# FFN down projection: one weight piece per Strassen-Winograd sum, a deeper weight look-ahead, and program-order scheduling of ScalarE and VectorE during the down steps

A Trainium2 kernel in Tile, reviewed for correctness before it was run.

## The reference

~~~python
import math
import jax, jax.numpy as jnp
from jax import lax
import numpy as np
D_MODEL = 1024
BATCH = 1
SEQ = 512
DEPTH = 2
CHUNK = 64
Q_BLOCK = 128
N_MIXERS = 2
MEM_LEN = 256
MEM_WIDTH = D_MODEL // 4
MEM_HEADS = 4
MEM_HEAD_DIM = MEM_WIDTH // MEM_HEADS
TOKEN_WIDTH = D_MODEL - MEM_WIDTH
MIX_WIDTH = TOKEN_WIDTH + MEM_WIDTH
DIFF_HEAD_DIM = 64
DIFF_HEADS = TOKEN_WIDTH // (2 * DIFF_HEAD_DIM)
DIFF_PROJ = 3 * TOKEN_WIDTH + MEM_WIDTH
GLA_HEADS = 4
GLA_V_DIM = TOKEN_WIDTH // GLA_HEADS
GLA_K_DIM = GLA_V_DIM // 2
GLA_GATE_RANK = 16
GLA_GATE_TAU = 16.0
GLA_PROJ = 2 * GLA_HEADS * GLA_K_DIM + 2 * TOKEN_WIDTH + GLA_GATE_RANK + MEM_WIDTH
REL_BUCKETS = 32
REL_MAX_DIST = 128
D_FF = ((8 * D_MODEL // 3 + 127) // 128) * 128
CONV_WIDTH = 3
EPS = 1e-6
N_DIFF_LAYERS = (DEPTH + N_MIXERS - 1) // N_MIXERS
N_GLA_LAYERS = DEPTH // N_MIXERS
kernel_name = 'hybrid_diffattn_gla_memxattn_convffn'
def rms_norm(x, g):
    xf = x.astype(jnp.float32)
    y = xf * lax.rsqrt(jnp.mean(xf * xf, axis=-1, keepdims=True) + EPS)
    return (y * g.astype(jnp.float32)).astype(x.dtype)
def t5_bucket(rel):
    half = REL_BUCKETS // 2
    max_exact = half // 2
    ret = jnp.where(rel > 0, half, 0)
    n = jnp.abs(rel)
    nf = jnp.maximum(n, 1).astype(jnp.float32)
    large = max_exact + (jnp.log(nf / max_exact) / math.log(REL_MAX_DIST / max_exact)
                         * (half - max_exact)).astype(jnp.int32)
    large = jnp.minimum(large, half - 1)
    return ret + jnp.where(n < max_exact, n, large)
def diff_attention(q, k, v, qk_norm_g, lam_vecs, out_norm_g, rel_bias, lam_init):
    B, S = q.shape[0], q.shape[1]
    H, d = DIFF_HEADS, DIFF_HEAD_DIM
    nb = S // Q_BLOCK
    q = rms_norm(q, qk_norm_g[0]) * (d ** -0.5)
    k = rms_norm(k, qk_norm_g[1])
    q = q.transpose(0, 2, 3, 1, 4)
    k = k.transpose(0, 2, 3, 1, 4)
    v = v.transpose(0, 2, 1, 3)
    lv = lam_vecs.astype(jnp.float32)
    lam = jnp.exp(jnp.sum(lv[0] * lv[1])) - jnp.exp(jnp.sum(lv[2] * lv[3])) + lam_init
    table = rel_bias.astype(jnp.float32)
    key_pos = jnp.arange(S)
    key_chunk = key_pos // CHUNK
    q_blocks = jnp.moveaxis(q.reshape(B, H, 2, nb, Q_BLOCK, d), 3, 0)
    def attend_block(args):
        qb, b_idx = args
        q_pos = b_idx * Q_BLOCK + jnp.arange(Q_BLOCK)
        logits = jnp.einsum('bhmqd,bhmkd->bhmqk', qb, k).astype(jnp.float32)
        bias = table[t5_bucket(key_pos[None, :] - q_pos[:, None])]
        logits = logits + jnp.transpose(bias, (2, 0, 1))[None, :, None]
        visible = key_chunk[None, :] <= (q_pos // CHUNK)[:, None]
        logits = jnp.where(visible, logits, -jnp.inf)
        p = jax.nn.softmax(logits, axis=-1)
        w = p[:, :, 0] - lam * p[:, :, 1]
        return jnp.einsum('bhqk,bhkv->bhqv', w.astype(v.dtype), v)
    o = lax.map(attend_block, (q_blocks, jnp.arange(nb)))
    o = o.transpose(1, 0, 3, 2, 4).reshape(B, S, H, 2 * d)
    o = rms_norm(o, out_norm_g) * (1.0 - lam_init)
    return o.reshape(B, S, H * 2 * d)
def gla_attention(q, k, v, r, gate_low, gate_w, gate_b, out_norm_g):
    B, S = q.shape[0], q.shape[1]
    H, dk, dv = GLA_HEADS, GLA_K_DIM, GLA_V_DIM
    nc = S // CHUNK
    f32 = jnp.float32
    log_a = jax.nn.log_sigmoid((gate_low @ gate_w + gate_b).astype(f32)) / GLA_GATE_TAU
    def to_chunks(t, dim):
        return t.astype(f32).reshape(B, nc, CHUNK, H, dim).transpose(0, 3, 1, 2, 4)
    qc = to_chunks(q, dk) * (dk ** -0.5)
    kc = to_chunks(k, dk)
    vc = to_chunks(v, dv)
    g = jnp.cumsum(to_chunks(log_a, dk), axis=3)
    g_end = g[:, :, :, -1:, :]
    eg, ieg = jnp.exp(g), jnp.exp(-g)
    a_past = jnp.einsum('bhnqd,bhnkd->bhnqk', qc * eg, kc * ieg)
    a_future = jnp.einsum('bhnqd,bhnkd->bhnqk', qc * ieg, kc * eg)
    t_idx = jnp.arange(CHUNK)
    scores = jnp.where(t_idx[None, :] <= t_idx[:, None], a_past, a_future)
    intra = jnp.einsum('bhnqk,bhnkv->bhnqv', scores, vc)
    kv = jnp.einsum('bhnkd,bhnkv->bhndv', kc * jnp.exp(g_end - g), vc)
    decay = jnp.exp(g_end[:, :, :, 0, :])
    def step(state, inp):
        kv_n, dec_n = inp
        return dec_n[..., None] * state + kv_n, state
    _, s_prev = lax.scan(step, jnp.zeros((B, H, dk, dv), f32),
                         (jnp.moveaxis(kv, 2, 0), jnp.moveaxis(decay, 2, 0)))
    inter = jnp.einsum('bhnqd,nbhdv->bhnqv', qc * eg, s_prev)
    o = (intra + inter).transpose(0, 2, 3, 1, 4).reshape(B, S, H, dv)
    o = rms_norm(o, out_norm_g).reshape(B, S, H * dv)
    return (o * jax.nn.silu(r.astype(f32))).astype(r.dtype)
def memory_cross_attention(q, mem, mem_norm_g, w_kv, qk_norm_g):
    B, S = q.shape[0], q.shape[1]
    M = mem.shape[1]
    q = q.reshape(B, S, MEM_HEADS, MEM_HEAD_DIM)
    kv = rms_norm(mem, mem_norm_g) @ w_kv
    k, v = jnp.split(kv, 2, axis=-1)
    k = k.reshape(B, M, MEM_HEADS, MEM_HEAD_DIM)
    v = v.reshape(B, M, MEM_HEADS, MEM_HEAD_DIM)
    q = rms_norm(q, qk_norm_g[0]) * (MEM_HEAD_DIM ** -0.5)
    k = rms_norm(k, qk_norm_g[1])
    logits = jnp.einsum('bqhd,bkhd->bhqk', q, k).astype(jnp.float32)
    p = jax.nn.softmax(logits, axis=-1)
    o = jnp.einsum('bhqk,bkhd->bqhd', p.astype(v.dtype), v)
    return o.reshape(B, S, MEM_WIDTH)
def conv_ffn(h, w_up, conv_w, conv_b, w_down):
    u = h @ w_up
    c = lax.conv_general_dilated(u, conv_w[:, None, :].astype(u.dtype), window_strides=(1,),
                                 padding=[(CONV_WIDTH - 1, 0)],
                                 dimension_numbers=('NWC', 'WIO', 'NWC'),
                                 feature_group_count=u.shape[-1]) + conv_b
    a, g = jnp.split(c, 2, axis=-1)
    return (jax.nn.silu(g) * a) @ w_down
def setup_inputs(seed: int = 0) -> dict:
    key = jax.random.key(seed)
    ks = jax.random.split(key, 21)
    f32 = jnp.float32
    def nrm(k, shape, scale):
        return jax.random.normal(k, shape, f32) * scale
    def gain(k, shape):
        return 1.0 + 0.05 * jax.random.normal(k, shape, f32)
    return {
        'x': nrm(ks[0], (BATCH, SEQ, D_MODEL), 1.0),
        'mem': nrm(ks[1], (BATCH, MEM_LEN, D_MODEL), 1.0),
        'rel_bias': nrm(ks[2], (REL_BUCKETS, DIFF_HEADS), 0.5),
        'attn_norm': gain(ks[3], (DEPTH, D_MODEL)),
        'ffn_norm': gain(ks[4], (DEPTH, D_MODEL)),
        'mem_norm': gain(ks[5], (DEPTH, D_MODEL)),
        'w_in_diff': nrm(ks[6], (N_DIFF_LAYERS, D_MODEL, DIFF_PROJ), D_MODEL ** -0.5),
        'diff_qk_norm': gain(ks[7], (N_DIFF_LAYERS, 2, DIFF_HEAD_DIM)),
        'diff_lambda': nrm(ks[8], (N_DIFF_LAYERS, 4, DIFF_HEAD_DIM), 0.1),
        'diff_out_norm': gain(ks[9], (N_DIFF_LAYERS, 2 * DIFF_HEAD_DIM)),
        'w_in_gla': nrm(ks[10], (N_GLA_LAYERS, D_MODEL, GLA_PROJ), D_MODEL ** -0.5),
        'gla_gate_w': nrm(ks[11], (N_GLA_LAYERS, GLA_GATE_RANK, GLA_HEADS * GLA_K_DIM), GLA_GATE_RANK ** -0.5),
        'gla_gate_b': nrm(ks[12], (N_GLA_LAYERS, GLA_HEADS * GLA_K_DIM), 0.1),
        'gla_out_norm': gain(ks[13], (N_GLA_LAYERS, GLA_V_DIM)),
        'w_mem_kv': nrm(ks[14], (DEPTH, D_MODEL, 2 * MEM_WIDTH), D_MODEL ** -0.5),
        'mem_qk_norm': gain(ks[15], (DEPTH, 2, MEM_HEAD_DIM)),
        'w_out': nrm(ks[16], (DEPTH, MIX_WIDTH, D_MODEL), MIX_WIDTH ** -0.5),
        'w_up': nrm(ks[17], (DEPTH, D_MODEL, 2 * D_FF), D_MODEL ** -0.5),
        'conv_w': nrm(ks[18], (DEPTH, CONV_WIDTH, 2 * D_FF), CONV_WIDTH ** -0.5),
        'conv_b': nrm(ks[19], (DEPTH, 2 * D_FF), 0.02),
        'w_down': nrm(ks[20], (DEPTH, D_FF, D_MODEL), D_FF ** -0.5),
    }
def reference(x, mem, rel_bias, attn_norm, ffn_norm, mem_norm, w_in_diff, diff_qk_norm,
              diff_lambda, diff_out_norm, w_in_gla, gla_gate_w, gla_gate_b, gla_out_norm,
              w_mem_kv, mem_qk_norm, w_out, w_up, conv_w, conv_b, w_down):
    B, S = x.shape[0], x.shape[1]
    tw = TOKEN_WIDTH
    for i in range(DEPTH):
        h = rms_norm(x, attn_norm[i])
        j = i // N_MIXERS
        if i % N_MIXERS == 0:
            proj = h @ w_in_diff[j]
            q = proj[..., :tw].reshape(B, S, DIFF_HEADS, 2, DIFF_HEAD_DIM)
            k = proj[..., tw:2 * tw].reshape(B, S, DIFF_HEADS, 2, DIFF_HEAD_DIM)
            v = proj[..., 2 * tw:3 * tw].reshape(B, S, DIFF_HEADS, 2 * DIFF_HEAD_DIM)
            mem_q = proj[..., 3 * tw:]
            lam_init = 0.8 - 0.6 * math.exp(-0.3 * i)
            mix = diff_attention(q, k, v, diff_qk_norm[j], diff_lambda[j], diff_out_norm[j],
                                 rel_bias, lam_init)
        else:
            proj = h @ w_in_gla[j]
            kw = GLA_HEADS * GLA_K_DIM
            q = proj[..., :kw]
            k = proj[..., kw:2 * kw]
            v = proj[..., 2 * kw:2 * kw + tw]
            r = proj[..., 2 * kw + tw:2 * kw + 2 * tw]
            gate_low = proj[..., 2 * kw + 2 * tw:2 * kw + 2 * tw + GLA_GATE_RANK]
            mem_q = proj[..., 2 * kw + 2 * tw + GLA_GATE_RANK:]
            mix = gla_attention(q, k, v, r, gate_low, gla_gate_w[j], gla_gate_b[j], gla_out_norm[j])
        cross = memory_cross_attention(mem_q, mem, mem_norm[i], w_mem_kv[i], mem_qk_norm[i])
        x = x + jnp.concatenate([mix.astype(x.dtype), cross.astype(x.dtype)], axis=-1) @ w_out[i]
        h = rms_norm(x, ffn_norm[i])
        x = x + conv_ffn(h, w_up[i], conv_w[i], conv_b[i], w_down[i])
    return x
_drawn_inputs = setup_inputs
def setup_inputs(seed=0):
    import zlib
    import numpy as np
    out = dict(_drawn_inputs(seed))
    spreads = {}
    factors = {'mem_norm': 8.0,
     'gla_gate_b': 3.493,
     'gla_out_norm': 12.316,
     'mem_qk_norm': 8.0,
     'conv_b': 2.956}
    for name, (base, spread) in spreads.items():
        noise = np.random.default_rng([zlib.crc32(name.encode()), seed]).standard_normal(out[name].shape)
        drawn = base * np.exp(spread * noise) if base else spread * noise
        out[name] = __import__('jax').numpy.asarray(drawn.astype(out[name].dtype))
    for name, factor in factors.items():
        out[name] = (out[name] * factor).astype(out[name].dtype)
    return out
~~~

## The kernel before

This version passed the check below.

Parts that the change does not touch are left out, as marked.

~~~python
import math
from bisect import bisect
from collections import deque
from contextlib import ExitStack
from itertools import cycle
import concourse.bass as bass
import concourse.tile as tile
from concourse import mybir
from concourse._compat import with_exitstack
F32 = mybir.dt.float32
F32R = mybir.dt.float32r
I32 = mybir.dt.int32
AF = mybir.ActivationFunctionType
ALU = mybir.AluOpType
AX = mybir.AxisListType
PSUM = bass.MemoryType.PSUM
DRAM = bass.MemoryType.DRAM
D = 1024
S = 512
KT = D // 128
NB = S // 128
MEM = 256
DFF = 2816
NJ = 2 * DFF // 128
EPS = 1e-6
LAM_INIT = 0.8 - 0.6 * math.exp(-0.3 * 0)
WTILE = 1024
GROUPS = (3, 4, 4)
XS = 36
WB = 5
RAWS = 6
STEPS, FILL = (8, 14, 20, 26), (3.2, 2.5, 1.2, 0.8, 1.3)
K8 = tuple(range(KT))
C4 = tuple(range(4))
PASS = ([[(c, (0, 1, 2)) for c in C4], [(c, (3, 6, 7, 4, 5)) for c in C4]],
        [[(c, (0, 1, 2, 6, 7)) for c in (0, 1, 2)] + [(3, (0, 1, 2))],
         [(c, (3, 4, 5)) for c in (0, 1, 2)] + [(3, (6, 7, 3, 4, 5))]])
def _ffn():
    steps, q = [], 0
    for i, nq in enumerate(GROUPS):
        steps += [("up", t) for t in range(2 * q + (i > 0), 2 * (q + nq) + (i + 1 < len(GROUPS)))]
        steps.append(("down", i))
        q += nq
    return steps
def _pieces():
    plan = []
    def piece(key, name, i, ks, *ranges):
        plan.append((key, name, i, ks, ranges))
    for l in range(2):
        if l == 0:
            w = "w_in_diff"
            piece(("qk", 0), w, 0, K8, (0, 256), (768, 1024))
            piece(("vm", 0), w, 0, K8, (1536, 1792), (2304, 2560))
            piece(("qk", 1), w, 0, K8, (256, 512), (1024, 1280))
            piece(("kv", 0), "w_mem_kv", 0, K8, (0, 512))
            piece(("v", 1), w, 0, K8, (1792, 2304))
            piece(("qk", 2), w, 0, K8, (512, 768), (1280, 1536))
            piece(("kv", 1), "w_mem_kv", 1, K8, (0, 512))
        else:
            w = "w_in_gla"
            piece(("gm", 1), w, 0, K8, (2304, 2576))
            for c in range(5):
                piece(("g", c), w, 0, K8, (512 * c, min(512 * c + 512, 2304)))
        for i, part in enumerate(PASS[l]):
            for c, ks in part:
                piece(("o", l, i, c), "w_out", l, ks, (256 * c, 256 * c + 256))
        base = 0
        for what, i in _ffn():
            if what == "up":
                for h in range(2):
                    f = DFF * h + 128 * i
                    piece(("u", l, i, h), "w_up", l, K8, (f, f + 128))
            else:
                for c in range(2):
                    piece(("dn", l, i, c), "w_down", l, GROUPS[i], (512 * c, 512 * c + 512))
    return plan
def _blocks():
    out = []
    for key, name, i, ks, ranges in _pieces():
        w = sum(b - a for a, b in ranges)
        if key[0] == "dn":
            base, (f, _) = sum(GROUPS[:key[2]]), ranges[0]
            ks = [tuple(2 * q + j for q in range(base, base + ks)) for j in range(2)]
            out.append([(name, i, ks[j], ((f + 256 * h, f + 256 * h + 256),), 256)
                        for h, j in ((0, 0), (1, 0), (1, 1), (0, 1))])
            continue
        step = WTILE // w
        out.append([(name, i, ks[j:j + step], ranges, w) for j in range(0, len(ks), step)])
    return out
class Filler:
    def __init__(self):
        self.q = deque()
        self.credit = 0.0
    def add(self, cost, fn):
        self.q.append((cost, fn))
    def mark(self, name):
        self.q.append((0.0, name))
    def _pop(self):
        cost, fn = self.q.popleft()
        if isinstance(fn, str):
            return fn
        fn()
        self.credit -= cost
        return None
    def fill(self, us):
        self.credit = min(self.credit, 0.0) + us
        while self.q and (self.credit > 0 or isinstance(self.q[0][1], str)):
            self._pop()
    def need(self, name):
        if any(fn == name for _, fn in self.q):
            credit = self.credit
            while self._pop() != name:
                pass
            self.credit = credit
    def flush(self):
        while self.q:
            self._pop()
        self.credit = 0.0
@with_exitstack
def trunk(ctx, tc, head_d, x_t, mem_t, wpack, cols_a_d, cols_d, conv_d, gate_d, rel_bias, diff_lambda, consts, onehot, out):
    nc = tc.nc
    mm = nc.tensor.matmul
    V, A, G = nc.vector, nc.scalar, nc.gpsimd
    perm = ctx.enter_context(tc.tile_pool(name="perm", bufs=1))
    xs = ctx.enter_context(tc.tile_pool(name="xs", bufs=1))
    wp = ctx.enter_context(tc.tile_pool(name="wp", bufs=2))
    cp = ctx.enter_context(tc.tile_pool(name="cp", bufs=4))
    ps = ctx.enter_context(tc.tile_pool(name="ps", bufs=2, space=PSUM))
    dr = ctx.enter_context(tc.tile_pool(name="dr", bufs=1, space=DRAM))
    ctx.enter_context(tc.manual_schedule(engines={mybir.EngineType.PE}))
    def bank(tag):
        return ps.tile([128, 512], F32, name=f"ps_{tag}", tag=tag)
    def xtile():
        return xs.tile([128, S], F32, name="xt", tag="xs", bufs=XS)
    def split_tiles(pool=None, tag="xs", bufs=XS):
        pool = pool or xs
        return (pool.tile([128, S], F32R, name=tag + "h", tag=tag, bufs=bufs),
                pool.tile([128, S], F32R, name=tag + "l", tag=tag, bufs=bufs))
    def small(name, bufs=None):
        return cp.tile([128, 16], F32, name=name, tag=name, bufs=bufs)
    def blk(b, w=128):
        return slice(w * b, w * b + w)
    C = perm.tile([128, 768], F32, name="C")
    ident, U, BEU = C[:, 0:128], C[:, 128:256], C[:, 256:384]
    MP, MF = C[:, 384:512].bitcast(I32), C[:, 512:640].bitcast(I32)
    ones = C[:, 640:768]
    eps = perm.tile([128, 1], F32, name="eps")
# ... lines 148 to 157 left out
    def rsqrt(src, n, inv, on_dve=False, y=None):
        v, t = small("rs_v")[:, :n], small("rs_t")[:, :n]
        y = small("rs_y")[:, :n] if y is None else y
        V.tensor_scalar(v, src, inv, EPS, op0=ALU.mult, op1=ALU.add)
        if on_dve:
            V.tensor_scalar(t.bitcast(I32), v.bitcast(I32), 1, None, op0=ALU.logical_shift_right)
            V.tensor_scalar(y.bitcast(I32), t.bitcast(I32), -1.0, 1597463007.0, op0=ALU.mult, op1=ALU.add)
            newton(v, y, t)
            newton(v, y, t)
        else:
            A.activation(y, src, AF.Ln, scale=inv, bias=eps)
            A.activation(y, y, AF.Exp, scale=-0.5)
        newton(v, y, t)
        return y
    plan, blocks, made = _pieces(), _blocks(), []
    at = [0]
    def split_weights(c, raw, hi, lo, pin=False):
        ins = A.copy(hi[:, c], raw[:, c])
        if pin:
            tc.keep_in_program_order(ins)
        V.tensor_sub(lo[:, c], raw[:, c], hi[:, c].bitcast(F32))
    def raw_tile():
        return wp.tile([128, WTILE], F32, name="raw", tag="raw", bufs=RAWS)
    def load_raw(raw, n):
        nc.sync.dma_start(raw[:, :n], wpack[at[0], :, :n])
        at[0] += 1
        return raw
    def make_sums(todo, c):
        n = len(todo[0][2]) * 256
        r11, r21, r22, r12 = (load_raw(raw_tile(), n) for _ in range(4))
        s1, s2 = raw_tile(), raw_tile()
        G.tensor_add(s1[:, :n], r21[:, :n], r22[:, :n])
        G.tensor_sub(s2[:, :n], s1[:, :n], r11[:, :n])
        parts = {}
        def give(name, raw):
            hi, lo = (wp.tile([128, WTILE], F32R, name=t, tag=t, bufs=WB) for t in ("whi", "wlo"))
            split_weights(slice(0, n), raw, hi, lo)
            parts[name] = hi, lo
        give("a11", r11)
        G.tensor_sub(r21[:, :n], r11[:, :n], r21[:, :n])
        give("s1", s1)
        if c == 0:
            give("a12", r12)
        give("s2", s2)
        if c == 1:
            give("a12", r12)
        G.tensor_sub(r12[:, :n], r12[:, :n], s2[:, :n])
        if c == 0:
            give("s4", r12)
        give("s3", r21)
        if c == 1:
            give("s4", r12)
        give("a22", r22)
        return parts
    def make_piece(raws=None, between=None):
        key = plan[len(made)][0]
        if key[0] == "dn":
            made.append(make_sums(blocks[len(made)], key[3]))
            return
        parts = []
        for i, (_, _, kk, _, w) in enumerate(blocks[len(made)]):
            n = len(kk)
            raw = load_raw(raw_tile(), n * w) if raws is None else raws[i]
            hi, lo = (wp.tile([128, WTILE], F32R, name=t, tag=t, bufs=WB) for t in ("whi", "wlo"))
            if between is not None and i == 3:
                between()
            split_weights(slice(0, n * w), raw, hi, lo, len(made) == 2)
            parts += [(hi[:, blk(j, w)], lo[:, blk(j, w)]) for j in range(n)]
        made.append(parts)
    used = [0]
    def weights(key):
        i = used[0]
        assert plan[i][0] == key, (plan[i][0], key)
        while len(made) < min(i + (4 if key[0] == "u" else 2), len(plan)):
            make_piece()
        used[0] += 1
        parts, made[i] = made[i], None
        return parts
    def split(hi, lo, src, gain):
        A.activation(hi, src, AF.Copy, scale=gain)
        V.scalar_tensor_tensor(lo, src, gain, hi.bitcast(F32), op0=ALU.mult, op1=ALU.subtract)
    F = Filler()
    def gemm(sh, sl, nb, key, w, evac, hook=None):
        got, open_ = [], {}
        def unit(b, k0, k1):
            if not got:
                got.extend(weights(key))
            if k0 == 0:
                open_[b] = bank("mm")[:, :w]
            p = open_[b]
            for k in range(k0, k1):
                hi, lo = got[k]
                mm(p, sh[k][:, blk(b)], hi, start=k == 0, stop=False)
                mm(p, sh[k][:, blk(b)], lo, start=False, stop=False)
                mm(p, sl[k][:, blk(b)], hi, start=False, stop=k == KT - 1)
            if k1 == KT:
                if hook is not None and b == 0:
                    hook()
                evac(b, open_.pop(b))
        for b in range(nb):
            for k in range(0, KT, 2):
                F.add(6 * w / 2370.0, lambda b=b, k=k: unit(b, k, k + 2))
    def product(p, parts, n, pairs, ids=None):
        ids = range(len(parts)) if ids is None else ids
        first, last = (ids[0], ids[-1]) if len(ids) == len(parts) else (0, len(parts) - 1)
        for i in ids:
            (hi, lo), (bh, bl) = parts[i], pairs[i]
            mm(p, hi[:, blk(n)], bh, start=i == first, stop=False)
            mm(p, hi[:, blk(n)], bl, start=False, stop=False)
            mm(p, lo[:, blk(n)], bh, start=False, stop=i == last)
    xT = [None] * KT
    xh, xl = [None] * KT, [None] * KT
    xres = dr.tile([KT, 128, S], F32, name="xres")
    bias_d = dr.tile([6, 640], F32, name="bias_d")
    cols_a = perm.tile([128, 32], F32, name="cols_a")
    cols = perm.tile([128, 26], F32, name="cols")
    cv = [perm.tile([128, 4, NJ], F32, name=f"cv{l}") for l in range(2)]
    gw = perm.tile([96, 384], F32, name="gw")
    nlam = perm.tile([128, 1], F32, name="nlam")
    kmT = [perm.tile([128, 2, MEM], F32, name=f"kmT{l}") for l in range(2)]
    vm = [perm.tile([128, 2, MEM], F32, name=f"vm{l}") for l in range(2)]
    r_x = perm.tile([128, 3, 4], F32, name="r_x")
    r_mem = perm.tile([128, 2], F32, name="r_mem")
    def col(i, t=cols):
        return t[:, i:i + 1]
    c_attn = lambda l, k: col(8 * l + k, cols_a)
    c_mem = lambda l, k: col(16 + 8 * l + k, cols_a)
    c_ffn = lambda l, k: col(8 * l + k)
    c_dq, c_dk = col(16), col(17)
    c_mq = lambda l: col(18 + 2 * l)
    c_mk = lambda l: col(19 + 2 * l)
    c_do = col(22)
    c_go = lambda t: col(23 + t)
    def group_norm(pool, y, nb, ng, d, on_dve=False):
        ss = small("ss")
# ... lines 293 to 299 left out
    def bias_rows(rb, oh, bs):
        for c in (slice(0, 512), slice(512, 640)):
            n = c.stop - c.start
            p = bank("lg")
# ... lines 304 to 315 left out
    def squares(src, acc):
        sq = xtile()
        A.activation(sq, src, AF.Square)
        if acc[0] is not None:
            V.tensor_add(sq, sq, acc[0])
        acc[0] = sq
    def token_rsqrt(tag, sq, nb, y, on_dve=False):
        p = bank(tag)
        for b in range(nb):
            mm(p[:, b:b + 1], sq[:, blk(b)], ones[:, 0:1], start=True, stop=True)
        return rsqrt(p[:, :nb], nb, 1.0 / D, on_dve, y=y)
    def small_vectors():
        for c in (c_dq, c_mq(0), c_mq(1)):
# ... lines 329 to 333 left out
    E = mybir.EngineType
    load = nc.sync.dma_start
    with tc.tile_pool(name="ini", bufs=1) as ip, tc.manual_schedule(engines={E.Activation, E.DVE, E.Pool, E.SP}):
        idle = ip.tile([128, 512], F32, name="idle")
        rb = ip.tile([32, 6], F32, name="rb")
        oh = ip.tile([32, 640], F32, name="oh")
# ... lines 340 to 345 left out
        raws = [ip.tile([128, WTILE], F32, name=f"raw{i}") for i in range(4)]
        A.dma_start(raws[0][:, blk(0, S)], wpack[0, :, blk(0, S)])
        head = ip.tile([128, 32 + S], F32, name="head")
        for c in (slice(0, 32 + S // 2), slice(32 + S // 2, 32 + S)):
            load(head[:, c], head_d[:, c])
        xT[0] = head[:, 32:]
# ... lines 352 to 359 left out
        load(oh, onehot)
        second = [load_raw(raw_tile(), WTILE) for _ in range(3)]
        load(cols, cols_d)
        load(lv, diff_lambda[0].rearrange("a b -> (a b)").partition_broadcast(128))
        parts, acc, split_w = [], [None], [None]
        made.append(parts)
        def operands(k):
            if k % 2 == 0:
                split_w[0] = [wp.tile([128, WTILE], F32R, name=n, tag=n, bufs=WB) for n in ("whi", "wlo")]
            c = blk(k % 2, S)
            hi, lo = split_w[0]
            xh[k], xl[k] = split_tiles()
            if k == 0:
                V.tensor_copy(hi[:, c], raws[0][:, c])
                V.tensor_sub(lo[:, c], raws[0][:, c], hi[:, c].bitcast(F32))
                for t in (blk(0, S // 2), blk(1, S // 2)):
                    split(xh[0][:, t], xl[0][:, t], xT[0][:, t], col(0, head))
            else:
                split(xh[k], xl[k], xT[k], col(k, head))
                split_weights(c, raws[k // 2], hi, lo)
            parts.append((hi[:, c], lo[:, c]))
            squares(xT[k], acc)
        operands(0)
        for k in range(KT):
            if k + 1 < KT:
                operands(k + 1)
            if k == 0:
                second.append(load_raw(raws[0], WTILE))
            if k == 4:
                bias_rows(rb, oh, bs)
            if k == KT - 2:
                make_piece(second, lambda: token_rsqrt("lg", acc[0], NB, r_x[:, 0]))
                weights(("qk", 0))
                small_vectors()
                for c in range(2):
                    load(bias_d[:, 512 * c:min(512 * c + 512, 640)], bs[c])
            hi, lo = parts[k]
            terms = (xh[k], hi), (xh[k], lo), (xl[k], hi)
            todo = [(b, i) for b in range(NB) for i in range(3)]
            for b, i in sorted(todo, key=lambda bi: bi[1]) if k == 0 else todo:
                xp, w = terms[i]
                mm(first[b], xp[:, blk(b)], w, start=k == 0 and i == 0, stop=k == KT - 1 and i == 2)
# ... lines 402 to 415 left out
    def mem_kv(l):
# ... lines 417 to 438 left out
        gemm(hs, ls, 2, ("kv", l), 512, ev,
             (lambda: token_rsqrt("lg", mem_acc[0], 2, r_mem)) if l == 0 else None)
        F.add(0.0, lambda: group_norm(None, km[0], 2, 4, 64))
        F.mark(f"kv{l}")
        return operands, keys
    class MemAttn:
        def __init__(self, pool, l, qm, mix, on_dve):
# ... lines 446 to 475 left out
        def turn(self, u):
# ... lines 477 to 480 left out
            pT = xtile()
            (V.tensor_copy if self.l or u % 2 == 0 else A.copy)(pT, pt)
            self.live[u] = pT
        def values(self, b):
            if b == 0:
                for hp in range(2):
                    self.mix[6 + hp] = split_tiles() if self.l else split_tiles(self.pool, "mx", 4)
            pT = self.live.pop(2 * b), self.live.pop(2 * b + 1)
            po = bank("sm" if self.l else "tp")
            for hp in range(2):
                for kb in range(2):
# ... lines 492 to 497 left out
    def diff_layer(pool, mix, acc):
        r = r_x[:, 0]
        qm = pool.tile([128, NB, MEM], F32, name="qm", bufs=1)
        v0 = pool.tile([128, NB, 256], F32, name="v0", bufs=1)
        v12 = pool.tile([128, NB, 512], F32, name="v12", bufs=1)
        vs = [v0, v12[:, :, 0:256], v12[:, :, 256:512]]
        qk = {}
        def halves(d0, d1):
            def ev(b, p):
                A.activation(d0[:, b], p[:, :256], AF.Copy, scale=r[:, b:b + 1])
                A.activation(d1[:, b], p[:, 256:], AF.Copy, scale=r[:, b:b + 1])
            return ev
        def project_qk(pr):
            qk[pr] = (pool.tile([128, NB, 256], F32, name="qs", bufs=1),
                      pool.tile([128, NB, 256], F32, name="ks", bufs=1))
# ... lines 513 to 518 left out
        def prepare(h):
            pr, j = divmod(h, 2)
            t2 = []
            for src, g, nm in zip(qk[pr], (c_dq, c_dk), ("qT", "kT")):
                dst = pool.tile([128, S], F32, name=nm, bufs=3)
# ... lines 524 to 526 left out
                A.activation(dst, p, AF.Copy, scale=g)
                t2.append(dst)
            sm = cp.tile([128, 16], F32, name="smd", tag="smd")
            heads[h] = dict(q=t2[0], k=t2[1], s2=sm.rearrange("p (m b) -> p m b", b=8),
                            nm=small("nmd"), rc=small("rcd"), v=vs[pr], j=j)
        live = {}
        def logits(u):
            h, i = divmod(u, 4)
            H = heads[h]
            nk = 128 * (i + 1)
            s2, nm, rc = H["s2"], H["nm"], H["rc"]
            if i == 0:
                bt = H["bt"] = pool.tile([128, S], F32, name="bt", bufs=2)
# ... lines 540 to 543 left out
            pls = bank("lg"), bank("lg")
            cuts = (0, nk) if i == 0 else (0, nk // 2, nk)
            for k0, k1 in zip(cuts, cuts[1:]):
                for m in range(2):
                    hh = blk(m, 64)
                    mm(pls[m][:, k0:k1], H["q"][hh, blk(i)], H["k"][hh, k0:k1], start=True, stop=True)
            for m in range(2):
# ... lines 551 to 553 left out
                V.tensor_tensor_reduce(
                    out=em[:, :nk], in0=pl[:, :nk], in1=H["bt"][:, 127 + 128 * i::-1], scale=-1.0,
                    scalar=1e38, op0=ALU.add, op1=ALU.min, accum_out=n1)
                A.activation(em[:, :nk], em[:, :nk], AF.Exp, scale=-1.0, bias=n1,
                             accum_out=s2[:, m, i:i + 1])
                e.append(em)
            V.reciprocal(rc[:, 2 * i:2 * i + 1], s2[:, 1, i:i + 1])
            V.tensor_scalar(rc[:, 2 * i + 1:2 * i + 2], rc[:, 2 * i:2 * i + 1],
                            s2[:, 0, i:i + 1], nlam, op0=ALU.mult, op1=ALU.mult)
            V.scalar_tensor_tensor(e[1][:, :nk], e[1][:, :nk], rc[:, 2 * i + 1:2 * i + 2],
                                   e[0][:, :nk], op0=ALU.mult, op1=ALU.add)
# ... lines 565 to 574 left out
        def values(u):
            h, i = divmod(u, 4)
            H = heads[h]
# ... lines 578 to 583 left out
            if i == 3:
# ... lines 585 to 590 left out
                o = H["o"] = pool.tile([128, NB, 128], F32, name="o", bufs=2)
                V.tensor_mul(o, po.rearrange("p (b d) -> p b d", d=128),
                             rs.unsqueeze(2).to_broadcast([128, NB, 128]))
        def finish(h):
            p = bank("tp")
            for b in range(NB):
# ... lines 597 to 600 left out
        qk[0] = (pool.tile([128, NB, 256], F32, name="qs", bufs=1),
                 pool.tile([128, NB, 256], F32, name="ks", bufs=1))
# ... lines 603 to 615 left out
        for t in range(28):
            if t == 0:
                project_qk(1)
                ops0, keys0 = mem_kv(0)
                gemm(xh, xl, NB, ("v", 1), 512, lambda b, p: A.activation(
                    v12[:, b], p, AF.Copy, scale=r[:, b:b + 1]))
                F.mark("v1")
# ... lines 623 to 662 left out
            if t % 4 == 3 and t >= 7:
                finish(t // 4 - 1)
        rest()
        F.flush()
    def gla_layer(pool, mix, acc):
        r = r_x[:, 2]
        qm = pool.tile([128, NB, MEM], F32, name="qm", bufs=1)
        q = pool.tile([128, NB, 384], F32, name="q", bufs=1)
        k = pool.tile([128, NB, 384], F32, name="k", bufs=1)
        v = pool.tile([128, NB, 768], F32, name="gv", bufs=1)
        rr = pool.tile([128, NB, 768], F32, name="rr", bufs=1)
        gl = pool.tile([128, NB, 16], F32, name="gl", bufs=1)
# ... lines 675 to 702 left out
        F.mark("qk")
        gemm(xh, xl, NB, ("g", 2), 512, lambda b, p: copy(v[:, b, 256:], p, b))
        F.mark("v")
        gemm(xh, xl, NB, ("g", 3), 512, lambda b, p: ev_r(b, p, 0, 512))
        F.mark("r0")
        gemm(xh, xl, NB, ("g", 4), 256, lambda b, p: ev_r(b, p, 512, 256))
        F.mark("r1")
        ma = MemAttn(pool, 1, qm, mix, True)
# ... lines 711 to 727 left out
        for h in range(4):
# ... lines 729 to 733 left out
            A.activation(t, t, AF.Ln, bias=1.0)
            V.scalar_tensor_tensor(la, pz[:96], 0.0, t, op0=ALU.min, op1=ALU.subtract)
            sums.append(pool.tile([96, S], F32, name=f"gs{h}", bufs=1))
            V.tensor_tensor_scan(sums[h], keep, la, 0.0, op0=ALU.mult, op1=ALU.add)
# ... lines 738 to 771 left out
        def products(h):
# ... lines 773 to 779 left out
            x = qx[h] = pool.tile([96, NB, 192], F32, name="qx", bufs=2)
# ... lines 781 to 802 left out
        def turn_keys(h):
# ... lines 804 to 806 left out
            kd[h] = pool.tile([128, 3, 96], F32, name="kd", bufs=1)
            A.copy(kd[h].rearrange("p b d -> p (b d)"), pt[:, :288])
        state = {}
        def states(h, b2):
            if h:
                F.need("v")
            p = bank("lg")
            bs = (0, 1) if b2 == 0 else (2,)
            for b in bs:
                mm(p[:96, blk(b % 2, 192)], kd[h][:, b], v[:, b, blk(h, 192)], start=True, stop=True)
            for b in bs:
                sl = p[:96, blk(b % 2, 192)]
                sn = pool.tile([96, 192], F32, name="st", bufs=4)
                if b == 0:
                    V.tensor_copy(sn, sl)
                else:
                    V.scalar_tensor_tensor(sn, state[b - 1], e2[h][:, b:b + 1], sl, op0=ALU.mult, op1=ALU.add)
                state[b] = sn
        def outputs(h, b2):
            hv = blk(h, 192)
            if b2 == 0:
                o_[h] = pool.tile([128, NB, 192], F32, name="go", bufs=2)
# ... lines 829 to 835 left out
        def gate(pair):
            F.need(f"r{pair}")
            for h in (2 * pair, 2 * pair + 1):
                V.tensor_mul(rr[:, :, blk(h, 192)], rr[:, :, blk(h, 192)], o_[h])
        def finish(pair):
            for t in range(3 * pair, 3 * pair + 3):
                p = bank("tp")
# ... lines 843 to 854 left out
        for h in range(4):
# ... lines 856 to 874 left out
            if h == 2:
                finish(0)
                load_x(xres)
                out_proj(1, mix, 0, None)
        gate(1)
        F.fill(8.0)
        finish(1)
        F.flush()
    def load_x(src):
# ... lines 884 to 886 left out
    def update(n, p, gain, acc):
        V.tensor_add(xT[n], xT[n], p)
        if gain is not None:
            settle(n, gain, acc)
    def settle(n, gain, acc):
# ... lines 892 to 894 left out
    def out_proj(l, mix, part, acc, late=None):
        got, kk = {}, dict(PASS[l][part])
        turns = cycle(("mm", "mm", "sm", "sm") if late is not None else ("mm", "sm") if acc else ("mm",))
        def unit(n, i):
            c, ks = n // 2, kk[n // 2]
            if i == 0:
                if c not in got:
                    got[c] = weights(("o", l, part, c))
                got["p", n] = bank(next(turns))
            p = got["p", n]
            product(p, got[c], n % 2, [mix[k] for k in ks], (i,))
            if i == len(ks) - 1:
                update(n, p, None if acc is None else (lambda k: c_ffn(l, k)), acc)
        def give(units):
            for u in units:
                F.add(0.65, lambda u=u: unit(*u))
        units = [(2 * c + n, i) for c, ks in PASS[l][part] for n in range(2) for i in range(len(ks))]
        if late is None:
            return give(units)
        early = [u for u in units if u[0] < 4 and kk[u[0] // 2][u[1]] != late]
        give([u for u in early if u[0] < 3])
        return lambda: give([u for u in early if u[0] == 3] + [u for u in units if u not in early])
    def ffn(pool, l, acc):
        rB = pool.tile([128, S], F32, name="rB", bufs=1)
        us = pool.tile([128, 4 * (S + 32)], F32, name="us", bufs=1)
# ... lines 920 to 922 left out
        nu = [0]
        def up(parts):
            i = nu[0]
            nu[0] += 1
            p = bank("mm" if i % 4 < 2 else "sm")
            product(p, parts, 0, list(zip(xh, xl)))
            return p, us[i % 4]
        def conv(p, u, j):
            V.tensor_mul(u[:, 2:], p, rB)
            c = pool.tile([128, S], F32, name="cvo", bufs=6)
            A.activation(c, u[:, 2:], AF.Identity, scale=cv[l][:, 2, j:j + 1], bias=cv[l][:, 3, j:j + 1])
            V.scalar_tensor_tensor(c, u[:, 1:S + 1], cv[l][:, 1, j:j + 1], c, op0=ALU.mult, op1=ALU.add)
            V.scalar_tensor_tensor(c, u[:, 0:S], cv[l][:, 0, j:j + 1], c, op0=ALU.mult, op1=ALU.add)
            return c
        def row_scales(sq):
            p = bank("tp")
# ... lines 939 to 944 left out
        def middle(n, m, op, prev):
            lo, hi = m[:, blk(0, 256)], m[:, blk(1, 256)]
            def put(dst, src):
                A.copy(dst[:, :, 0:256], src)
                V.tensor_sub(dst[:, :, 256:512], src, dst[:, :, 0:256].bitcast(F32))
            one = lambda t: t.rearrange("p (a b) -> p a b", a=1)
            if n == 0:
                t = pool.tile([128, 4, 256], F32, name="mt", bufs=1)
                b11, t1 = (xs.tile([128, S], F32R, name=x, tag="xs", bufs=XS) for x in ("b11", "t1"))
                G.tensor_sub(t[:, 0], hi, lo)
                put(one(b11), one(lo))
                put(one(t1), t[:, 0:1])
                op.update(b11=b11, t1=t1)
                return t, hi
            t, hi0 = prev
            G.tensor_sub(t[:, 1], hi, t[:, 0])
            G.tensor_sub(t[:, 2], hi, hi0)
            G.tensor_sub(t[:, 3], lo, t[:, 1])
            r = pool.tile([128, 5, S], F32R, name="mid", bufs=max(GROUPS))
            put(r[:, 0:2], m.rearrange("p (a b) -> p a b", a=2))
            put(r[:, 2:5], t[:, 1:4])
            op.update(zip(("b21", "b22", "t2", "t3", "t4"), (r[:, i] for i in range(5))))
        def down(g, mids, finish):
            last, ks = len(mids) - 1, tuple(range(len(mids)))
            parts, banks = {}, {}
            def step(c, tag, w, m, ks=ks, start=False):
                if c not in parts:
                    parts[c] = weights(("dn", l, g, c))
                if start:
                    banks[c, tag] = bank(tag)
                p = banks[c, tag]
                hi, lo = parts[c][w]
                for k in ks:
                    mv = mids[k][m]
                    for n in range(2):
                        o, ws = p[:, blk(n, 256)], slice(256 * k + 128 * n, 256 * k + 128 * n + 128)
                        terms = (hi, mv[:, 0:256]), (hi, mv[:, 256:512]), (lo, mv[:, 0:256])
                        for i, (a, b) in enumerate(terms):
                            mm(o, a[:, ws], b, start=start and (k, n, i) == (0, 0, 0), stop=k == last and i == 2,
                               skip_group_check=True)
            def add(c, tag, f, t):
                for n in range(2):
                    x = xT[4 * c + 2 * f + n][:, blk(t, 256)]
                    V.tensor_add(x, x, banks[c, tag][:, blk(n, 256)])
            def done(c, f):
                for n in range(2):
                    finish(4 * c + 2 * f + n)
            step(0, "lg", "a11", "b11", ks[:-1], True)
            step(0, "tp", "s1", "t1", ks[:-1], True)
            step(0, "mm", "a12", "b21", ks[:-1], True)
            step(0, "lg", "a11", "b11", ks[-1:])
            add(0, "lg", 0, 0)
            step(0, "tp", "s1", "t1", ks[-1:])
            add(0, "tp", 1, 1)
            step(0, "mm", "a12", "b21", ks[-1:])
            add(0, "mm", 0, 0)
            step(0, "lg", "s2", "t2")
            add(0, "lg", 0, 1)
            step(0, "tp", "s4", "b22")
            add(0, "tp", 0, 1)
            done(0, 0)
            step(0, "lg", "s3", "t3")
            add(0, "lg", 1, 1)
            step(1, "lg", "a11", "b11", start=True)
            add(1, "lg", 0, 0)
            step(0, "lg", "a22", "t4")
            add(0, "lg", 1, 0)
            done(0, 1)
            step(1, "tp", "s1", "t1", start=True)
            add(1, "tp", 1, 1)
            step(1, "lg", "s2", "t2")
            add(1, "lg", 0, 1)
            step(1, "mm", "a12", "b21", start=True)
            add(1, "mm", 0, 0)
            step(1, "lg", "s3", "t3")
            add(1, "lg", 1, 1)
            step(1, "tp", "s4", "b22")
            add(1, "tp", 0, 1)
            done(1, 0)
            step(1, "lg", "a22", "t4")
            add(1, "lg", 1, 0)
            done(1, 1)
        acc2, mids, live = [None], [], []
        def finish(n):
            if l == 0:
                settle(n, lambda k: c_attn(1, k), acc2)
                nc.sync.dma_start(xres[n], xT[n])
            else:
                nc.sync.dma_start(out[n], xT[n])
        for what, i in _ffn():
            if what == "up":
                ua = up(weights(("u", l, i, 0)))
                if i == 0:
                    row_scales(acc[0])
                ug = up(weights(("u", l, i, 1)))
                ca = conv(*ua, i)
                cg = conv(*ug, 22 + i)
                A.activation(cg, cg, AF.Silu)
                V.tensor_mul(ca, ca, cg)
                if i % 2 == 0:
                    live = [{}, None]
                    mids.append(live[0])
                live[1] = middle(i % 2, ca, *live)
            else:
                n, last = GROUPS[i], i == len(GROUPS) - 1
                if last and l == 0:
                    tables("natural_log_exp_and_others")
                down(i, mids[:n], finish if last else lambda n: None)
                mids = mids[n:]
        return acc2
    acc = None
    for l in range(2):
        with tc.tile_pool(name=f"at{l}", bufs=2) as pool:
            mix = [None] * 8
            sums, acc = acc, [None]
            if l == 0:
                diff_layer(pool, mix, acc)
            else:
                gla_layer(pool, mix, sums)
                out_proj(1, mix, len(PASS[1]) - 1, acc)
                F.flush()
        with tc.tile_pool(name=f"ff{l}", bufs=2) as pool:
            acc = ffn(pool, l, acc)
def _constants():
    import numpy as np
    i = np.arange(128)
    same = (i[:, None] // 64) == (i[None, :] // 64)
    le = i[:, None] <= i[None, :]
    c = np.zeros((128, 768), np.float32)
# ... lines 1074 to 1083 left out
    onehot = (np.arange(32)[:, None] == bucket[None, :]).astype(np.float32)
    return c, np.ascontiguousarray(onehot[:, ::-1])
def kernel(**inputs):
    import numpy as np
# ... lines 1088 to 1094 left out
    def wide(a, n):
        return a.reshape(n, 128).T
    blocks = [b for piece in _blocks() for b in piece]
    wpack = np.zeros((len(blocks), 128, WTILE), np.float32)
    for i, (name, l, ks, ranges, w) in enumerate(blocks):
        t = f[name][l].reshape(-1, 128, f[name].shape[-1])[list(ks)]
        t = np.concatenate([t[:, :, a:b] for a, b in ranges], axis=-1)
        wpack[i, :, :len(ks) * w] = t.transpose(1, 0, 2).reshape(128, -1)
    go = f["gla_out_norm"][0]
    two = lambda a: np.concatenate([a, a], axis=-1).reshape(-1, 128).T
    cols_a = np.concatenate([wide(f["attn_norm"], 16), wide(f["mem_norm"], 16)], axis=1)
    layouts = {
# ... lines 1107 to 1122 left out
    for name, a in layouts.items():
        a = np.ascontiguousarray(a)
        arrays[f"in_{name}_dram"] = a
        args.append(nc.dram_tensor(f"in_{name}_dram", a.shape, mybir.dt.from_np(a.dtype),
                                   kind="ExternalInput").ap())
    args.append(nc.dram_tensor("out_0_dram", (KT, 128, S), F32, kind="ExternalOutput").ap())
    with _tile.TileContext(nc) as tc:
        trunk(tc, *args)
    r = _run(nc, [arrays], core_ids=[0])
    return np.ascontiguousarray(r.results[0]["out_0_dram"].reshape(D, S).T).reshape(1, S, D)
~~~

## The change

Each half of a down-projection group used to build all seven weight sums in one piece. The sums now become separate pieces, planned in the order `DOWN` in which the matmuls consume them, so each high/low split is issued shortly before its use. `weights` looks ahead `WB` pieces for up and down keys, which is meant to keep all five split buffers occupied. ScalarE and VectorE run in program order inside `down`, so that splits and PSUM additions interleave as written.

~~~diff
--- before.py
+++ after.py
@@ -28,8 +28,10 @@
 GROUPS = (3, 4, 4)
 XS = 36
 WB = 5
 RAWS = 6
+DOWN = ((0, "a11"), (0, "s1"), (0, "a12"), (0, "s2"), (0, "s4"), (0, "s3"), (1, "a11"), (0, "a22"),
+        (1, "s1"), (1, "s2"), (1, "a12"), (1, "s3"), (1, "s4"), (1, "a22"))
 STEPS, FILL = (8, 14, 20, 26), (3.2, 2.5, 1.2, 0.8, 1.3)
 K8 = tuple(range(KT))
 C4 = tuple(range(4))
 PASS = ([[(c, (0, 1, 2)) for c in C4], [(c, (3, 6, 7, 4, 5)) for c in C4]],
@@ -70,20 +72,20 @@
                 for h in range(2):
                     f = DFF * h + 128 * i
                     piece(("u", l, i, h), "w_up", l, K8, (f, f + 128))
             else:
-                for c in range(2):
-                    piece(("dn", l, i, c), "w_down", l, GROUPS[i], (512 * c, 512 * c + 512))
+                for c, name in DOWN:
+                    piece(("d", l, i, c, name), "w_down", l, (), (512 * c, 512 * c + 512))
     return plan
 def _blocks():
     out = []
     for key, name, i, ks, ranges in _pieces():
         w = sum(b - a for a, b in ranges)
-        if key[0] == "dn":
+        if key[0] == "d":
             base, (f, _) = sum(GROUPS[:key[2]]), ranges[0]
-            ks = [tuple(2 * q + j for q in range(base, base + ks)) for j in range(2)]
+            ks = [tuple(2 * q + j for q in range(base, base + GROUPS[key[2]])) for j in range(2)]
             out.append([(name, i, ks[j], ((f + 256 * h, f + 256 * h + 256),), 256)
-                        for h, j in ((0, 0), (1, 0), (1, 1), (0, 1))])
+                        for h, j in ((0, 0), (1, 0), (1, 1), (0, 1))] if key[4] == "a11" else [])
             continue
         step = WTILE // w
         out.append([(name, i, ks[j:j + step], ranges, w) for j in range(0, len(ks), step)])
     return out
@@ -181,39 +183,30 @@
     def load_raw(raw, n):
         nc.sync.dma_start(raw[:, :n], wpack[at[0], :, :n])
         at[0] += 1
         return raw
-    def make_sums(todo, c):
-        n = len(todo[0][2]) * 256
-        r11, r21, r22, r12 = (load_raw(raw_tile(), n) for _ in range(4))
-        s1, s2 = raw_tile(), raw_tile()
-        G.tensor_add(s1[:, :n], r21[:, :n], r22[:, :n])
-        G.tensor_sub(s2[:, :n], s1[:, :n], r11[:, :n])
-        parts = {}
-        def give(name, raw):
-            hi, lo = (wp.tile([128, WTILE], F32R, name=t, tag=t, bufs=WB) for t in ("whi", "wlo"))
-            split_weights(slice(0, n), raw, hi, lo)
-            parts[name] = hi, lo
-        give("a11", r11)
-        G.tensor_sub(r21[:, :n], r11[:, :n], r21[:, :n])
-        give("s1", s1)
-        if c == 0:
-            give("a12", r12)
-        give("s2", s2)
-        if c == 1:
-            give("a12", r12)
-        G.tensor_sub(r12[:, :n], r12[:, :n], s2[:, :n])
-        if c == 0:
-            give("s4", r12)
-        give("s3", r21)
-        if c == 1:
-            give("s4", r12)
-        give("a22", r22)
-        return parts
+    wsums = {}
+    def make_sum(key, todo):
+        n, name = 256 * GROUPS[key[2]], key[4]
+        r = wsums.setdefault(key[:4], {})
+        v = lambda t: r[t][:, :n]
+        if name == "a11":
+            for t in ("a11", "s3", "a22", "a12"):
+                r[t] = load_raw(raw_tile(), n)
+            r["s1"], r["s2"] = raw_tile(), raw_tile()
+            G.tensor_add(v("s1"), v("s3"), v("a22"))
+            G.tensor_sub(v("s2"), v("s1"), v("a11"))
+            G.tensor_sub(v("s3"), v("a11"), v("s3"))
+        if name == "s4":
+            r["s4"] = r["a12"]
+            G.tensor_sub(v("s4"), v("s4"), v("s2"))
+        hi, lo = (wp.tile([128, WTILE], F32R, name=t, tag=t, bufs=WB) for t in ("whi", "wlo"))
+        split_weights(slice(0, n), r[name], hi, lo)
+        return hi, lo
     def make_piece(raws=None, between=None):
         key = plan[len(made)][0]
-        if key[0] == "dn":
-            made.append(make_sums(blocks[len(made)], key[3]))
+        if key[0] == "d":
+            made.append(make_sum(key, blocks[len(made)]))
             return
         parts = []
         for i, (_, _, kk, _, w) in enumerate(blocks[len(made)]):
             n = len(kk)
@@ -227,9 +220,9 @@
     used = [0]
     def weights(key):
         i = used[0]
         assert plan[i][0] == key, (plan[i][0], key)
-        while len(made) < min(i + (4 if key[0] == "u" else 2), len(plan)):
+        while len(made) < min(i + (WB if key[0] in "ud" else 2), len(plan)):
             make_piece()
         used[0] += 1
         parts, made[i] = made[i], None
         return parts
@@ -967,14 +960,14 @@
         def down(g, mids, finish):
             last, ks = len(mids) - 1, tuple(range(len(mids)))
             parts, banks = {}, {}
             def step(c, tag, w, m, ks=ks, start=False):
-                if c not in parts:
-                    parts[c] = weights(("dn", l, g, c))
+                if (c, w) not in parts:
+                    parts[c, w] = weights(("d", l, g, c, w))
                 if start:
                     banks[c, tag] = bank(tag)
                 p = banks[c, tag]
-                hi, lo = parts[c][w]
+                hi, lo = parts[c, w]
                 for k in ks:
                     mv = mids[k][m]
                     for n in range(2):
                         o, ws = p[:, blk(n, 256)], slice(256 * k + 128 * n, 256 * k + 128 * n + 128)
@@ -1048,9 +1041,10 @@
             else:
                 n, last = GROUPS[i], i == len(GROUPS) - 1
                 if last and l == 0:
                     tables("natural_log_exp_and_others")
-                down(i, mids[:n], finish if last else lambda n: None)
+                with tc.manual_schedule(engines={E.Activation, E.DVE}):
+                    down(i, mids[:n], finish if last else lambda n: None)
                 mids = mids[n:]
         return acc2
     acc = None
     for l in range(2):
~~~

## The check

The check is the build for the chip, then a run in the instruction-level simulator with its race detector on. The run must end, and the outputs must be finite and agree with the reference within bounds. The ways it can end:

A. it passes
B. a data race: two accesses to the same memory (SBUF, PSUM or DRAM) that nothing orders, a PSUM bank conflict among them
C. a semaphore race: a wait that different increments can meet, or an increment or clear that is not ordered with a wait and can change what the wait sees
D. deadlock or hang: instructions wait on each other for ever, whether the build finds the cycle, the simulator stops, or the run times out
E. NaN or inf turns up in an output or on the way
F. wrong values: finite, but they differ from the reference by more than the check allows
G. a read of memory that was never written or still holds another tile's data, or an access out of bounds
H. the build refuses the kernel: no space, an operand or instruction that the hardware rules do not allow, or a check of the builder such as low-precision accumulation
I. the chip stops the program with an error

## The review, before the run

**Plan and packing (safe).** `DOWN` has 14 entries, and its order matches the first use of each `(c, w)` in `down`. That satisfies `assert plan[i][0] == key`. Only `a11` carries DRAM blocks, in the order r11, r21, r22, r12, and `make_sum` loads `a11`, `s3`, `a22`, `a12` in the same order. `at[0]` therefore stays aligned with `wpack`.

**Algebra (safe).** s1 = r21+r22, s2 = s1−r11, s3 = r11−r21 and s4 = r12−s2, as before. The in-place `s4` subtraction is emitted after the `a12` split in both halves (pieces 2 and 4; pieces 10 and 12).

**Raw slots (safe).** `RAWS` = 6, and piece 6 `(1,"a11")` asks for six more. The last one, `s2`, waits for c=0's `a22` raw, which piece 7's split frees. Piece 6's own split needs only its loaded `a11`. Pool and SP are not in the new manual block, so `s2` can wait without blocking the split.

**PSUM (safe).** The banks, start flags and add order are unchanged. Tile orders each accumulating matmul behind the VectorE read of the same bank.

**Split slots `whi`/`wlo`, five each, inside a group.** At `weights(d_j)` piece j+4 is made and needs the slot of piece j−1.
- For j=1 and j=2 the holders d0 and d1 still have a last-k matmul to come. Those matmuls depend on no later ScalarE or VectorE instruction.
- From j=3 on, the matmuls of d_{j−1} are already emitted, and the adds they wait for are earlier in VectorE order.
- Groups 0 and 1 continue into `u` pieces, which use one tile each, so the count holds. Layer 1's last group is bounded by `len(plan)`.

**Layer 0, last group: least trust.** After d13 the plan holds `("gm",1)`, `("g",0)`, `("g",1)`, `("g",2)`. These are not one-tile pieces. `gm` has width 272, so `step` = 3 and it makes 3 tiles. Each of `g` 0 to 2 has width 512, so `step` = 2 and it makes 4 tiles. The look-ahead `WB if key[0] in "ud"` counts pieces, not tiles.

- `weights(d10)` makes `gm`. Its three tiles wait for d9, d10 and d11. Those matmuls need only adds emitted earlier, so this gets through.
- `weights(d11)`, inside `step(1, "lg", "s3", "t3")`, makes `g0`. Tile g0_0 takes d12's slot. The five slots then hold d13, gm0, gm1, gm2 and g0_0.
- g0_1 needs one of those released. The `gm` and `g0` tiles are read by layer 1's projections, which come later on PE and need `xh[6]` and `xh[7]`. Those are made by `done(1, 1)`, still later on ScalarE and VectorE.
- That leaves d13, `(1,"a22")`. Its matmul accumulates into the `lg` bank that `add(1, "lg", 1, 1)` must read first.
- That add is emitted after `weights(d11)` returns. Under `tc.manual_schedule(engines={E.Activation, E.DVE})` it stands behind `V.tensor_sub(lo[:, c], ...)` for g0_1.

The cycle is: the g0_1 split waits for d13's slot, d13's matmul waits for the add, and the add waits behind the g0_1 split. PE is in program order too, so it cannot run other work to free a slot.

Even if d13's slot came free, g0_2 would need a `gm` slot, and the settles feeding the `gm` matmuls stand behind it. By d13 the look-ahead has asked for 3+4+4+4 = 15 tiles from five slots.

The old version also made pieces ahead of their slots: seven tiles per `dn` piece and an early `gm`. There ScalarE and VectorE were free to run the adds and settles first. The new manual block removes that freedom. The wait is over tile slots, so the build should report it before any simulation.

**Numerics, uninitialised reads, races.** The same operands and terms are used, every tile is written before it is read, and Tile supplies the semaphores. Nothing suspicious was found.

A 0.05, B 0.01, C 0.01, D 0.88, E 0.005, F 0.015, G 0.01, H 0.015, I 0.005.

Forecast: D

## The result

The version deadlocked.

~~~text
DeadlockException: Deadlock detected!
Tile whi_5816 (needed by I-5818, InstTensorCopy from kernel.py::177) is waiting for a slot of tag 'whi' (without tag= or offset=, a tile's tag is its name) of pool 'wp' (bufs=5); all of that tag's slots are held by whi_5733, whi_5765, whi_5771, whi_5777, whi_5810.
Tile raw_5876 (needed by I-5877, InstDMACopy from kernel.py::184) is waiting for a slot of tag 'raw' (without tag= or offset=, a tile's tag is its name) of pool 'wp' (bufs=6); all of that tag's slots are held by raw_5814, raw_5820, raw_5826, raw_5858, raw_5864, raw_5870.
If the tiles on a line above must be live at the same time, raise bufs= for their tag or give some of them another tag.
  line 1123, in kernel: with _tile.TileContext(nc) as tc:
~~~

## The repair

A later version passed the same check. Against the failing version:

~~~diff
--- before.py
+++ after.py
@@ -215,19 +215,21 @@
             if between is not None and i == 3:
                 between()
             split_weights(slice(0, n * w), raw, hi, lo, len(made) == 2)
             parts += [(hi[:, blk(j, w)], lo[:, blk(j, w)]) for j in range(n)]
         made.append(parts)
     used = [0]
     def weights(key):
         i = used[0]
         assert plan[i][0] == key, (plan[i][0], key)
-        while len(made) < min(i + (WB if key[0] in "ud" else 2), len(plan)):
+        size = lambda j: max(len(blocks[j]), 1) if plan[j][0][0] != "d" else 1
+        while len(made) <= i or (len(made) < len(plan) and (
+                sum(map(size, range(i, len(made) + 1))) <= WB if key[0] in "ud" else len(made) < i + 2)):
             make_piece()
         used[0] += 1
         parts, made[i] = made[i], None
         return parts
     def split(hi, lo, src, gain):
         A.activation(hi, src, AF.Copy, scale=gain)
         V.scalar_tensor_tensor(lo, src, gain, hi.bitcast(F32), op0=ALU.mult, op1=ALU.subtract)
     F = Filler()
     def gemm(sh, sl, nb, key, w, evac, hook=None):
@@ -1036,19 +1038,19 @@
                 V.tensor_mul(ca, ca, cg)
                 if i % 2 == 0:
                     live = [{}, None]
                     mids.append(live[0])
                 live[1] = middle(i % 2, ca, *live)
             else:
                 n, last = GROUPS[i], i == len(GROUPS) - 1
                 if last and l == 0:
                     tables("natural_log_exp_and_others")
-                with tc.manual_schedule(engines={E.Activation, E.DVE}):
+                with tc.manual_schedule(engines={E.Activation, E.DVE, E.Pool}):
                     down(i, mids[:n], finish if last else lambda n: None)
                 mids = mids[n:]
         return acc2
     acc = None
     for l in range(2):
         with tc.tile_pool(name=f"at{l}", bufs=2) as pool:
             mix = [None] * 8
             sums, acc = acc, [None]
             if l == 0:
~~~

## Which parts matter

Each of these was run through the same check:

- only the part of the repair at lines 224 to 224 (from `while len(made) < min(i + (WB if key[0] in "ud" else 2), len(plan)):`) of the failing version: passed the check
- only the part of the repair at lines 1045 to 1045 (from `with tc.manual_schedule(engines={E.Activation, E.DVE}):`) of the failing version: deadlocked, as before

## Why

**Lines at fault.** In the failing version `while len(made) < min(i + (WB if key[0] in "ud" else 2), len(plan)):` counts pieces, but `bufs=WB` counts tiles. The two agree for `u` and `d` pieces, which take one `whi`/`wlo` pair each. They disagree where layer 0's last down group looks into layer 1: `("gm", 1)` is 272 wide and takes three pairs, and `("g", 0)` and `("g", 1)` take four each.

**Who is who in the message.** The numbers can be counted out, taking tiles and instructions as sharing one counter. A split in `make_piece` uses six numbers: raw, DMA, `whi`, `wlo`, copy, sub. A step with four mids has 24 matmuls and two adds, plus one bank tile if it starts a bank. Write dN for entry N of `DOWN`.
- `weights` for d9 makes d13: `whi_5733`. Matmuls 5737–5760 and adds 5761–5762 follow.
- `weights` for d10 makes `gm`: 5763–5780, with `whi_5765`, `whi_5771` and `whi_5777`. Bank 5781, matmuls up to 5805 and adds 5806–5807 follow.
- `weights` for d11, key `(1, "s3")`, makes `("g", 0)`: 5808–5831. `whi_5810` gets a slot; `whi_5816` is the waiter. Matmuls 5832–5855 and adds 5856–5857 of `add(1, "lg", 1, 1)` follow.
- `weights` for d12 makes `("g", 1)`, whose raws are 5858, 5864, 5870 and 5876.

Every number in the message falls where this count puts it.

**The cycle, in code order.**
1. The holder `whi_5733` (d13) is written first.
2. The waiter's copy I-5818 comes next, with its `V.tensor_sub(lo[:, c], raw[:, c], hi[:, c].bitcast(F32))`.
3. `add(1, "lg", 1, 1)` comes after that.
4. The matmuls that read d13, `step(1, "lg", "a22", "t4")`, come last.

The copy waits for d13's slot. That slot is released only after the d13 matmuls. Those accumulate into the `lg` bank, so they wait for VectorE's add to read it. Under `tc.manual_schedule(engines={E.Activation, E.DVE})` the add stands behind the `tensor_sub`, which waits for the copy.

The other four holders are `gm` and the first `("g", 0)` tile. Their readers are layer 1 projections, later still on PE.

The raw line is a consequence. Six raws belong to `("g", 0)` tiles 1–3 and `("g", 1)` tiles 0–2. Their splits cannot run, so the seventh load has no slot.

**The repair.** For `u` and `d` keys the new loop at line 224 adds up `size(j)` from `i` to the candidate piece and goes ahead while the sum is at most `WB`. For d10 the sum would be 4+3 = 7 and for d11 3+3 = 6, so `gm` is not made there. At d12 it is 2+3 = 5, so `gm` is made, in slots whose last matmuls are already written. `("g", 0)` never fits inside `down`. The `len(made) <= i` term still makes the piece being asked for.

This change alone passed the check. It is a cure: the splits of d5 and d6 still wait for the slots of d0 and d1, whose last-k matmuls stand later in the code, but by the code no split in `down` now waits for a `whi` or `wlo` slot whose release depends on a ScalarE or VectorE instruction written after it.

Adding `E.Pool` to the manual block deadlocked as before when run alone, so it does not cure this fault, and the change at line 224 does not need it.

**Not settled.** Dropping the new manual block while keeping the old line 224 was not run. That the earlier version passed with ScalarE and VectorE free to reorder there suggests program order is a necessary part, but that version's look-ahead also reached no further into layer 1 than `gm`. Raising `WB` was not run either.

## On a chip

The builder stops before there is a program, so nothing reaches a chip. If this order were emitted with matching semaphore waits, ScalarE, VectorE and PE would wait on one another for ever. This rests on the order in the code and on the Trainium skill, "Debugging Trainium Hangs", which names an unsatisfiable set of dependencies as a cause of hangs.

## The review in hindsight

The review was right, down to the tile. The deciding step was "The look-ahead `WB if key[0] in "ud"` counts pieces, not tiles", followed by working out tiles per piece from `step = WTILE // w` at the one boundary where the next pieces are not single tiles. It named the holders as "d13, gm0, gm1, gm2 and g0_0" and the waiter as g0_1. The five held names and `whi_5816` are exactly these when the numbers are counted out. Placing `add(1, "lg", 1, 1)` after the split in VectorE's program order then closed the cycle.

One small gap is that the item "Raw slots (safe)" followed only the sum pieces. The `gm` and `g` pieces also draw on `RAWS` = 6, and the tool's second line shows that tag full. This is a consequence of the `whi` wait and does not alter the verdict.

## What to carry to other kernels

When a look-ahead is deepened to match a pool's `bufs=`, check that both count the same unit, and check it where the plan passes into the next phase, whose pieces may take several tiles each. When engines are put in program order, find for each tile that waits for a slot the last reader of each tile that holds one of the tag's slots. If every such reader depends on an instruction that stands, on one of those engines, behind the waiter's first write or behind something that waits for it, the build deadlocks. Bound the look-ahead by the sum of tiles from the requested piece to the candidate piece, as the repair at line 224, which passed, does for `u` and `d` keys.
